# A change to a kernel

A Trainium2 kernel in raw Bass. Each change is traced through the code before it is run; then its result is given, and at the end why.

## The inputs

From the reference program:

~~~python
D_MODEL = 1024
BATCH = 1
SEQ = 512
DEPTH = 2
N_META = 16
NORM_EPS = 1e-6
SSM_D_INNER = 2 * D_MODEL
SSM_HEAD_DIM = 64
SSM_HEADS = SSM_D_INNER // SSM_HEAD_DIM
SSM_GROUPS = 4
SSM_HEADS_PER_GROUP = SSM_HEADS // SSM_GROUPS
SSM_STATE = 128
SSM_CONV = 4
SSM_CHUNK = 256
SSM_CONV_DIM = SSM_D_INNER + 2 * SSM_GROUPS * SSM_STATE
SSM_IN_DIM = SSM_D_INNER + SSM_CONV_DIM + SSM_HEADS
SB_HEAD_DIM = 64
SB_HEADS = D_MODEL // SB_HEAD_DIM
SB_WIDTH = SB_HEADS * SB_HEAD_DIM
SB_Q_BLOCK = 128
D_FF = 256 * ((8 * D_MODEL // 3 + 255) // 256)
FFN_CONV = 3
HEAD_DIM = 64
FOX_HEADS = 8
RET_HEADS = 8
FOX_WIDTH = FOX_HEADS * HEAD_DIM
RET_WIDTH = RET_HEADS * HEAD_DIM
EVEN_MIX_WIDTH = FOX_WIDTH + RET_WIDTH
FOX_Q_BLOCK = 128
RET_CHUNK = 128
EVEN_SIZES = (FOX_WIDTH, FOX_WIDTH, FOX_WIDTH, FOX_HEADS, RET_WIDTH, RET_WIDTH, RET_WIDTH, EVEN_MIX_WIDTH)
EVEN_IN = sum(EVEN_SIZES)
EVEN_SPLITS = tuple(int(v) for v in np.cumsum(EVEN_SIZES)[:-1])
NSA_HEADS = 16
def setup_inputs(seed=0):
    out = dict(first_inputs(seed))
    for name, value in second_inputs(seed + 1).items():
        if name != "x":
            out[name + "_2"] = value
    return out
def setup_inputs(seed=0):
    import zlib
    import numpy as np
    out = dict(_drawn_inputs(seed))
    spreads = {}
    factors = {'kv_norm': 4.857,
     'sb_norm': 8.0,
     'ffn_norm': 2.926,
     'ffn_conv_b': 2.876,
     'even_b_f_2': 42.352,
     'even_gn_g_2': 2.894,
     'odd_norm_g_2': 3.478,
     'odd_b_gate_2': 7.019,
     'odd_pe_k_2': 8.0,
     'odd_pe_v_2': 3.523}
    for name, (base, spread) in spreads.items():
        noise = np.random.default_rng([zlib.crc32(name.encode()), seed]).standard_normal(out[name].shape)
        drawn = base * np.exp(spread * noise) if base else spread * noise
        out[name] = jnp.asarray(drawn.astype(out[name].dtype))
    for name, factor in factors.items():
        out[name] = (out[name] * factor).astype(out[name].dtype)
    return out
~~~

## The kernel

This version passes the check below. Parts that the changes do not touch are left out, as marked.

~~~python
from contextlib import ExitStack
import numpy as np
import concourse.bass as bass
from concourse import mybir
F32 = mybir.dt.float32
ACT = mybir.ActivationFunctionType
ALU = mybir.AluOpType
AX = mybir.AxisListType
P = 128
D = 1024
KD = D // P
META = 16
S = 512
L = META + S
LH = L // 2
BANK = 512
EPS = 1e-6
GN_EPS = 1e-5
BIG = 1e30
# ... lines 20 to 22 left out
DI = 2048
# ... lines 24 to 28 left out
DH = 64
FOXH = 8
RETH = 8
NH = 16
# ... lines 33 to 35 left out
R = 4
# ... lines 37 to 40 left out
WEIGHT_GAIN = {"sbk": "kv_norm", "sbv": "kv_norm", "sbq": "sb_norm"}
def layout(fields):
    at, out = 0, {}
# ... lines 44 to 61 left out
def ssd_order():
# ... lines 63 to 78 left out
    order = [("dt", 0, 0), ("stat", 0, 0)] + projections(0) + [("dtt", 0, 0), ("z", 0, 0), ("end", 0, 0)]
# ... lines 80 to 84 left out
        last = g == GROUPS - 1
# ... lines 86 to 122 left out
TILES = [("ssd", len(SSD_M)), ("ffn0a", 22), ("down0a", 8), ("ffn0b", 22), ("down0b", 8),
# ... lines 124 to 128 left out
         ("od_vs", 4), ("od_vw", 4), ("od_z", 8), ("ck", 2), ("ck2", 1), ("cv", 2), ("cv2", 1), ("oout", 8)]
SPLIT_RUNS = [("ssd", "od_z"), ("oout", "oout")]
SBU = 3 * SBH // 2
SBW = 1360
TOP = 17.0
# ... lines 134 to 142 stand in the diff
        out[name] = at
        at += n
    return out, at
U0, N_UNITS = bases(STREAM)
M0, N_TILES = bases(TILES)
# ... lines 148 to 151 left out
for _stage, _units in STREAM:
    for _i, (_a, _b) in enumerate(SPLIT_RUNS):
# ... lines 154 to 163 left out
def build(nc, x_in, stream, down, params_in, tables_in, out):
    ctx = ExitStack()
    with ctx:
        def sb(name, shape):
            return ctx.enter_context(nc.sbuf_tensor(name, shape, F32))
# ... lines 169 to 176 left out
        def sem(name):
            if name not in sems:
                sems[name] = ctx.enter_context(nc.semaphore(name))
            return sems[name]
# ... lines 181 to 184 left out
        sq = sb("sq", [P, 2, L])
        sd = sb("sd", [P, L])
# ... lines 187 to 191 left out
        arena, arena_at = sb_at("arena", [P, ARENA])
        ident_b = ctx.enter_context(nc.sbuf_tensor("ident_b", [P, P], mybir.dt.bfloat16))
        hidden_b = ctx.enter_context(nc.sbuf_tensor("hidden_b", [P, P], mybir.dt.bfloat16))
        PS = [ctx.enter_context(nc.psum_tensor(f"PS{i}", [P, 2 * BANK], F32)) for i in range(2)]
        PC = ctx.enter_context(nc.psum_tensor("PC", [P, 2, BANK], F32))
        PD = ctx.enter_context(nc.psum_tensor("PD", [P, 2, BANK], F32))
        def prm(name, rows=P):
            at, n = PARAMS[name]
            return par[0:rows, at:at + n]
# ... lines 201 to 221 left out
        def r32(ap, first=None):
            for at, cols, t in rounded[ap.tensor.name]:
                if at == first or first is None and at <= ap.offset < at + cols:
                    return bass.AP(tensor=t, offset=ap.offset - at if at else ap.offset,
                                   ap=((cols, P),) + tuple(ap.ap)[1:])
        def split(ap, first=None):
            return r32(ap, first).bitcast(F32)
# ... lines 229 to 232 left out
        yh, yl = (arena[:, n * KD * S:(n + 1) * KD * S].rearrange("p (k l) -> p k l", k=KD) for n in range(2))
# ... lines 234 to 250 left out
        ident, ones = prm("ident"), prm("ones")
# ... lines 252 to 255 left out
        w_ready = [sem(f"w_ready{r}") for r in range(R)]
# ... lines 257 to 284 left out
        def signal(eng, *what):
            eng.drain()
            for s in what:
                eng.sem_inc(s, 1)
        def slot_of(stage, r):
            return (N0[stage] + r) % R
        def tile_wait(eng, stage, it, per, j):
            eng.wait_ge(ps_full, it * per + M0[stage] + j + 1)
# ... lines 293 to 296 left out
        def acquire(eng, stage, it, per, j):
            assert per % 2 == 0 or isinstance(it, int) and it == 0
            eng.wait_ge(free_of(stage, j), it * (per // 2) + (M0[stage] + j) // 2 + 1)
# ... lines 300 to 330 left out
        ev = carve([("q", 8, S), ("k", 8, S), ("vf", 4, S), ("vr", 4, S), ("z", 8, S), ("negc", S), ("NB", 2, S),
                    ("decay", 2, S), ("go", S), ("gd", S), ("mean", P), ("nm", 4, 4), ("rs", 4, 4), ("X", 4, 2, S),
                    ("PT", 2, 2, S)])
        def mix_pair(n):
            return n // 6, n % 6 < 3, n % 3
        def mix_parts(n):
            _, ret, part = mix_pair(n)
            tiles = ([(0, 0)], [(1, 0), (3, 384)], [(2, 0)]) if ret else ([(3, 0)], [(2, 0), (0, 384)], [(1, 0)])
            return [(a, at, S - P * a if ret else P * (a + 1)) for a, at in tiles[part]]
        def mix_s(n, e):
            return PS[n % 2][:, e * BANK:(e + 1) * BANK]
        def part_of(n):
            return 3 * (n // 6) + max(n % 6 - 3, 0), 3 * (n // 6) + min(n % 6, 3)
# ... lines 344 to 364 stand in the diff
        NORM = {n: i for i, n in enumerate(["ffn0", "sb", "ffn1", "even", "odd", "last"])}
        H_BASE = {n: 8 * i for n, i in NORM.items()}
        U_BASE = {n: 8 * i for n, i in NORM.items()}
        HI_BASE = {"ffn0": 0, "sb": 8, "ffn1": 16, "even": 24, "odd": 32}
        SQ_BASE = {"ffn0": 0, "sb": 8, "ffn1": 16, "even": 24, "odd": 40, "last": 48}
# ... lines 370 to 376 left out
        def _(sp):
            def load_stage(stage, n, first_unit=0):
# ... lines 379 to 382 left out
                def load(it, r, first):
                    if in_run:
                        h = H0[stage] + r
                        slot, ready = raw_slot(h), raw_ready[h % HS]
                        if run_start and first and r < HS:
                            sp.wait_ge(ps_full, M0[stage])
                        elif not first or h >= HS:
                            done, value = rest_done(h - 2)
                            sp.wait_ge(done, value if first else it * R + value)
                    else:
# ... lines 393 to 400 left out
                        elif stage == "cv":
                            sp.wait_ge(ps_full, M0["ck"])
                        elif before in RUN_OF:
                            sp.wait_ge(ps_full, M0[stage])
                        elif n_ >= R:
                            sp.wait_ge(ps_full, used_up(U0[stage] + r - R))
# ... lines 407 to 432 left out
            for stage, n in STREAM:
# ... lines 434 to 443 left out
                if stage == "od_vw":
                    sp.wait_ge(sem("pad2"), 1)
                    for which, (raw, moved) in enumerate((("kc", 1), ("vc", 1), ("ks", 0), ("kw", 0))):
                        sp.wait_ge(sem("odk_full"), 2 * which + 2)
                        for gg in range(NG):
                            src = odr[raw][DH * (gg % 2):DH * (gg % 2) + DH, gg // 2, :]
                            dst = od["A2"][:, which, gg, :] if moved else od["ksd" if raw == "ks" else "kwd"][:, gg, :]
                            sp.dma_start(dst[0:DH, 0:S], src).then_inc(sem("dup"), 16)
                            sp.dma_start(dst[DH:P, 0:S - moved], src[:, moved:S]).then_inc(sem("dup"), 16)
# ... lines 453 to 462 left out
        def _(pe):
# ... lines 464 to 502 left out
            def unit_ready(stage, it, r):
                if stage in RUN_OF:
                    done, value = rest_done(H0[stage] + r)
                    pe.wait_ge(done, it * R + value)
                else:
                    pe.wait_ge(w_ready[slot_of(stage, r)], 16 * it + 16 * ((N0[stage] + r) // R + 1))
# ... lines 509 to 675 left out
            neg_tri, neg_ones = prm("neg_tri"), prm("neg_ones")
            def sb_scores(u):
# ... lines 678 to 680 left out
                def part(e, a, key, n, q0, q1, start):
# ... lines 682 to 712 left out
            def sb_sums(u):
                def add(e, a, w, rhs):
# ... lines 715 to 772 left out
            def mix_scores(n):
                t, ret, part = mix_pair(n)
# ... lines 775 to 807 left out
            def fox_outputs(n):
                t, _, part = mix_pair(n)
# ... lines 810 to 823 left out
            def ret_outputs(n):
                t, _, part = mix_pair(n)
# ... lines 826 to 842 left out
            def group_mean(t, which):
# ... lines 844 to 846 left out
                mm(PD[:, 1, :], ev["mean"], ev["go"], start=True, stop=True).then_inc(sem("gm_full"), 1)
# ... lines 848 to 869 left out
            project_units("eout", 4, yl, yh, (sem("y_full"), [2 * k + 1 if k < 4 else 2 * k - 8 for k in range(KD)]))
# ... lines 871 to 884 left out
            for which, stage in enumerate(("ck", "cv")):
# ... lines 886 to 902 left out
                else:
                    for g in range(NG):
                        for hid in range(2):
                            last = mm(t[:, g * DH:(g + 1) * DH], od["h1v"][:, hid, g, :, :].rearrange("p a b -> p (a b)"),
                                      prm("wv2").rearrange("p (a m) -> p a m", a=2)[:, hid, :], start=hid == 0, stop=hid == 1)
                last.then_inc(ps_full, 1)
            pe.wait_ge(sem("od_full"), 5)
# ... lines 910 to 917 stand in the diff
                                rows = slice(DH * e, DH * e + DH)
                                c = (4 * j + a) * CB
                                last = mm(odd_s(n, e)[:, c:c + CB], od["q"][rows, 2 * t + j, a * P:(a + 1) * P],
                                          od["kcmp"][rows, t * CB:(t + 1) * CB], start=True, stop=True)
                else:
                    for m, (b, a, at, w) in enumerate(odd_tiles(n)):
                        for e in range(2):
                            rows = slice(DH * e, DH * e + DH)
                            last = mm(odd_s(n, e)[:, at:at + w], od["q"][rows, t, a * P:(a + 1) * P],
                                      od["kwd" if b else "ksd"][rows, t // 2, 0:w], start=m == 0, stop=True,
                                      skip_group_check=m > 0)
                last.then_inc(sem("ns_s"), 1)
            def odd_transposes(n):
                f, c = odd_before(n)
                pe.wait_ge(sem("ns_c0"), f)
                if ODD[n][0] == "blocks":
                    pe.wait_ge(sem("cp_full"), c + 1)
                    for a in range(4):
                        last = nc.tensor.transpose(PC[:, 0, a * P:(a + 1) * P], od_x[:, n % 4, 1, a * P:(a + 1) * P], ident)
                    last.then_inc(sem("ct_full"), 1)
                    return
# ... lines 939 to 981 stand in the diff
        def _(act):
            A = nc.scalar.activation
            act.wait_ge(loaded, 16)
            def hand_over(name, h, k, high=None):
                width = h.shape[2]
                act.wait_ge(h_upd, H_BASE[name] + k + 1)
                if high is not None:
                    A(r32(high[:, k, 0:width]), h[:, k, :], ACT.Copy, scale=gain_of(name, k)).then_inc(sem("uh_full"), 1)
# ... lines 990 to 995 left out
                else:
                    if k >= 2:
                        act.wait_ge(sem("sq_seen"), SQ_BASE[name] + k - 1)
                    A(sq[:, k % 2, 0:width], h[:, k, :], ACT.Square).then_inc(sq_full, 1)
            def deviation(name, width, tokens=False):
                pc = PC[:, :, :].rearrange("p a b -> p (a b)")
                v0 = V0 if width == L else 0
                bias = prm("eps2" if name == "even" else "eps")
# ... lines 1004 to 1015 left out
            def high_part(stage, it, r):
# ... lines 1017 to 1022 left out
                act.wait_ge(raw_ready[h % HS], it * (R // HS) * 16 + 16 * (h // HS + 1))
                if real in WEIGHT_GAIN:
                    for k in range(KD):
                        cols = slice(256 * k, 256 * k + 256)
                        last = A(r32(high_slot(h)[:, cols]), raw_slot(h)[:, cols], ACT.Copy,
                                 scale=prm(WEIGHT_GAIN[real])[:, k:k + 1])
                    last.then_inc(sem("high_full"), 1)
                else:
                    A(r32(high_slot(h)[:, 0:width]), raw_slot(h)[:, 0:width], ACT.Copy).then_inc(sem("high_full"), 1)
# ... lines 1032 to 1044 left out
            for k in range(KD):
                if k % 2 == 0:
                    act.wait_ge(sem(f"x_in{k // 2}"), 16)
                A(r32(uh[:, k, :]), hT[:, k, :], ACT.Copy, scale=prm("ssd_norm")[:, k:k + 1]).then_inc(sem("uh0_full"), 1)
                if k >= 2:
                    act.wait_ge(sem("sum_seen"), k - 1)
                A(sq[:, k % 2, :], hT[:, k, :], ACT.Square).then_inc(sem("square_full"), 1)
            high_part("ssd", 0, 1)
            def act_step(what, g, j):
# ... lines 1054 to 1056 left out
                if what == "dt":
                    act.wait_ge(sem("sum0_full"), 1)
                    A(sd[:, :], sums, ACT.Sqrt, bias=prm("eps"), scale=1.0 / D)
                    signal(act, sem("sd0_full"))
# ... lines 1061 to 1068 left out
                    signal(act, sem("sp_full"))
# ... lines 1070 to 1077 left out
                elif what == "end":
# ... lines 1079 to 1081 left out
                    A(ssd["w2"][:, 1:5, :], ssd["w2"][:, 1:5, :], ACT.Exp).then_inc(sem("w2_exp"), 1)
                    A(ssd["dC"][:, :, :], t[:, 0:160].rearrange("p (a b) -> p a b", a=5), ACT.Exp).then_inc(free, 1)
                    A(ssd["eacs"][:, 1:5, :], ssd["acsT"][:, 1:5, :], ACT.Exp).then_inc(sem("dc_full"), 1)
                elif what == "bt":
# ... lines 1086 to 1088 left out
                    signal(act, sem("btok_full"), free)
                elif what == "l0":
                    act.wait_ge(sem("l0_full"), g + 1)
                    A(ssd["L0"][0:META, :, :], ssd["L0"][0:META, :, :], ACT.Exp).then_inc(sem("l0_exp"), 1)
                elif what == "decay":
                    act.wait_ge(sem("dm_full"), HPG * g + j + 1)
                    A(decays(j), decays(j), ACT.Exp).then_inc(sem("dm_exp"), 1)
                elif what == "yt":
# ... lines 1097 to 1099 left out
                    A(sq[:, j % 2, :], x_of(g)[:, j, :], ACT.Square).then_inc(sem("gsq_full"), 1)
                elif what == "gs":
                    act.wait_ge(ps_full, M + 1)
                    A(ssd["GA"], t[:, V0:V0 + L], ACT.Sqrt, bias=prm("eps"), scale=1.0 / 512)
                    signal(act, sem("gsd_full"), free)
                elif what == "rc":
                    for q in range(4):
                        act.wait_ge(sem("y3_full"), 4 * g + q + 1)
                        A(r32(y_high(g)[:, q, :], 0), x_of(g)[:, q, :], ACT.Copy).then_inc(sem("yh_full"), 1)
# ... lines 1109 to 1115 left out
            def ffn_act(i):
                deviation(f"ffn{i}", L)
                act.wait_ge(sem("fpad"), i + 1)
                for half, part in enumerate("ab"):
                    stage = f"ffn{i}{part}"
                    n0 = DK * (2 * i + half)
                    for r in range(DK):
                        for m, raw in ((0, "rawg"), (1, "rawv")):
                            if raw_tile(i, half, r, m) >= 0:
                                tile_wait(act, stage, 0, 2 * R, 2 * r + m)
                                A(ffn[raw][:, FCONV - 1:], tile_of(stage, 2 * r + m)[:, V0:V0 + L], ACT.Copy)
                                signal(act, raw_full, free_of(stage, 2 * r + m))
                        tile_wait(act, stage, 0, 2 * R, 2 * r + 1)
# ... lines 1129 to 1142 left out
            def evacuate_v(stage, n_units, tokens, dst, done):
                tt = -(-tokens // P)
                for r in range(n_units):
                    for t in range(tt):
                        n = min(P, tokens - t * P)
                        tile_wait(act, stage, 0, 2, r * tt + t)
                        A(dst[0:n, t, 256 * r:256 * (r + 1)], tile_of(stage, r * tt + t)[0:n, 0:256], ACT.Copy,
                          scale=rstd_t[0:n, t:t + 1]).then_inc(free_of(stage, r * tt + t), 1)
                    high_next(stage, 0, r)
                signal(act, sem(done))
# ... lines 1153 to 1158 left out
            def sb_softplus(u):
                for e in range(2):
                    a_ = sbm["A"][:, e, sb_zone(u)]
                    act.wait_ge(sem("z_top"), 2 * u + e + 1)
                    A(a_, a_, ACT.Exp).then_inc(sem("z_exp"), 1)
                for e in range(2):
                    a_ = sbm["A"][:, e, sb_zone(u)]
                    act.wait_ge(sem("z_exp"), 2 * u + e + 1)
                    A(a_, a_, ACT.Ln, bias=1.0).then_inc(sem("l_full"), 1)
            def sb_weights(u):
                for e in range(2):
                    act.wait_ge(sem("c_full"), 2 * u + e + 1)
                    A(sbm["W"][:, e, sb_zone(u)], sb_z(u, e), ACT.Exp).then_inc(sem("w_exp"), 1)
            def sb_high(j):
                act.wait_ge(sem("o_full"), j + 1)
                A(r32(oh[:, j, :], 0), sb_out(j), ACT.Copy).then_inc(sem("oT_high"), 1)
# ... lines 1175 to 1195 left out
            signal(act, sem("fl_l"))
# ... lines 1197 to 1201 left out
            def silu_z(stage, z, base):
# ... lines 1203 to 1207 left out
                signal(act, sem("z_full2"))
            silu_z("ev_z", ev["z"], 0)
            nc.scalar.preload_act_table_set("natural_log_exp_and_others")
            def fox_exp(n):
                f = part_of(n)[0]
                act.wait_ge(sem("fx_x"), f + 1)
                for e in range(2):
# ... lines 1215 to 1218 left out
                    signal(act, sem("fx_e"))
            def fox_copy(n):
# ... lines 1221 to 1223 left out
                A(ev["PT"][:, n % 2, 1, 0:used], PC[:, 1, 0:used], ACT.Copy).then_inc(sem("fx_c1"), 1)
            def forget_copy(t):
                if t:
                    act.wait_ge(sem("fx_x"), 3 * t)
                for e in range(2):
                    act.wait_ge(sem("nb_ps"), 2 * t + e + 1)
                    A(ev["NB"][:, e, :], PC[:, e, :], ACT.Copy).then_inc(sem("nb_full"), 1)
            def mix_high(c, k):
                act.wait_ge(sem("y_raw"), c + 1)
                A(r32(yh[:, k, :], 0), sq[:, c % 2, 0:S], ACT.Copy).then_inc(sem("y_high"), 1)
            for n in range(MIX + 2):
# ... lines 1235 to 1241 left out
                if n % 6 == 2:
                    act.wait_ge(sem("ro_full"), t + 1)
                    A(ev["go"], PD[:, 1, :], ACT.Copy).then_inc(sem("go_full"), 1)
# ... lines 1245 to 1247 left out
                if n % 6 == 4:
                    act.wait_ge(sem("gm_full"), 2 * t + 2)
                    A(ev["go"], PD[:, 1, :], ACT.Ln, bias=prm("gn_eps")).then_inc(sem("gl_full"), 1)
                    act.wait_ge(sem("gl_full"), t + 1)
                    A(ev["go"], ev["go"], ACT.Exp, scale=-0.5).then_inc(sem("gr_full"), 1)
# ... lines 1253 to 1261 left out
            signal(act, sem("gates_full"))
# ... lines 1263 to 1268 left out
            for which, stage in enumerate(("ck", "cv")):
                for hid in range(2):
# ... lines 1271 to 1283 left out
                    signal(act, free_of(stage, hid), sem("h1_full"))
                tile_wait(act, stage + "2", 0, 2, 0)
                t = tile_of(stage + "2", 0)
                if which == 0:
                    A(od["kcmp"], t[:, 0:P], ACT.Copy)
                else:
                    act.wait_ge(sem("vbd_zero"), 1)
                    for i in range(4):
                        rows = slice(CB * i, CB * (i + 1))
                        A(od["Vbd"][rows, :, i * DH:(i + 1) * DH], t[rows, 0:256].rearrange("p (g d) -> p g d", g=NG), ACT.Copy)
                signal(act, free_of(stage + "2", 0), sem("od_full"))
# ... lines 1295 to 1312 stand in the diff
                    return
                act.wait_ge(sem("ns_t"), 2 * f + 2)
# ... lines 1315 to 1329 stand in the diff
            deviation("last", S)
        @block.vector
        def _(dve):
            V = nc.vector
            for b in range(2):
# ... lines 1335 to 1338 left out
            def take_over(name, h, k, low=None, high=None):
                width = h.shape[2]
                if low is not None:
                    dve.wait_ge(sem("uh_full"), HI_BASE[name] + k + 1)
                    V.scalar_tensor_tensor(r32(low[:, k, 0:width]), h[:, k, :], gain_of(name, k),
                                           split(high[:, k, 0:width]), ALU.mult, ALU.subtract).then_inc(u_full, 1)
                acc, squared = sd[:, 0:width], sq[:, k % 2, 0:width]
                if name == "even":
                    for n, (acc, eps) in enumerate(((sd[:, 0:S], 0.0), (sq[:, 1, 0:S], 0.0))):
# ... lines 1348 to 1352 left out
                        signal(dve, sem("sq_seen"))
                else:
# ... lines 1355 to 1359 left out
                    elif k > 1:
                        V.tensor_tensor(acc, acc, squared, ALU.add)
                        signal(dve, sem("sq_seen"))
                if k == KD - 1:
                    if name == "even":
                        V.scalar_tensor_tensor(sd[:, 0:S], sq[:, 1, 0:S], EPS, sd[:, 0:S], ALU.mult, ALU.add)
                    signal(dve, sem("total_full"))
            def inverse(name, width, tokens=False):
                dve.wait_ge(sd_full, NORM[name] + 1)
                V.reciprocal(rstd[:, 0:width], sd[:, 0:width])
                if tokens:
# ... lines 1371 to 1374 left out
                    signal(dve, sem("rstd_full"))
# ... lines 1376 to 1397 left out
            for k in range(KD):
# ... lines 1399 to 1401 left out
                V.scalar_tensor_tensor(r32(uT[:, k, :]), hT[:, k, :], prm("ssd_norm")[:, k:k + 1], split(uh[:, k, :]),
                                       ALU.mult, ALU.subtract).then_inc(sem("u0_full"), 1)
# ... lines 1404 to 1408 left out
                elif k > 1:
                    V.tensor_tensor(sd[:, :], sd[:, :], sq[:, k % 2, :], ALU.add)
                    signal(dve, sem("sum_seen"))
# ... lines 1412 to 1417 left out
            def dve_step(what, g, j):
# ... lines 1419 to 1421 left out
                if what == "dt":
# ... lines 1423 to 1431 left out
                    signal(dve, sem("dtv_full"), ps_free[dt_M % 2])
# ... lines 1433 to 1460 left out
                elif what == "z":
                    dve.wait_ge(ps_full, M + 1)
                    V.tensor_tensor(Zs[:, j, :], t[:, V0:V0 + L], rstd[:, :], ALU.mult)
                    signal(dve, sem("zraw_full"), free)
# ... lines 1465 to 1468 left out
                elif what == "dtt":
# ... lines 1470 to 1474 left out
                    signal(dve, sem("acsT_full"), free)
                elif what == "end":
                    dve.wait_ge(ps_full, M + 1)
                    V.tensor_tensor(ssd["w2"][0:META, 0, :], t[0:META, 0:32], ssd["acsT"][0:META, 0, :], ALU.subtract)
                    V.tensor_tensor(ssd["w2"][:, 1:5, :], t[:, 32:160].rearrange("p (a b) -> p a b", a=4),
                                    ssd["acsT"][:, 1:5, :], ALU.subtract).then_inc(sem("wdiff_full"), 1)
# ... lines 1481 to 1683 left out
            signal(dve, sem("tails_full"))
# ... lines 1685 to 1688 left out
            scaled("sbq", 8, sbm["qT"], L, DH ** -0.5, sem("qkv_full"),
# ... lines 1690 to 1693 left out
                    V.tensor_scalar(sbm["A"][:, e, sb_zone(u)], sb_z(u, e), TOP, None, ALU.min).then_inc(sem("z_top"), 1)
# ... lines 1695 to 1716 left out
            scaled("ev_qf", 4, ev["q"][:, 0:4, :], S, DH ** -0.5, sem("ev_full"))
# ... lines 1718 to 1729 left out
            signal(dve, sem("fl_v"), free_of("ev_f", 0))
# ... lines 1731 to 1736 left out
            signal(dve, sem("negc_full"))
# ... lines 1738 to 1745 left out
            def mix_x(n):
                t, ret, _ = mix_pair(n)
# ... lines 1748 to 1759 left out
                for e in range(2):
                    for m, (a, at, w) in enumerate(mix_parts(n)):
                        c = 2 * e + m
                        V.tensor_tensor_reduce(out=ev["X"][:, n % 4, e, at:at + w], in0=mix_s(n, e)[:, at:at + w],
                                               in1=ev["NB"][:, e, 0:w], scale=-1.0, scalar=3e38, op0=ALU.add, op1=ALU.min,
                                               accum_out=ev["nm"][:, n % 4, c:c + 1])
                signal(dve, sem("fx_x"))
            def fox_copy(n):
# ... lines 1768 to 1770 left out
                V.tensor_copy(ev["PT"][:, n % 2, 0, 0:used], PC[:, 0, 0:used]).then_inc(sem("fx_c0"), 1)
            def mix_low(c, k):
                dve.wait_ge(sem("y_high"), c + 1)
                V.tensor_tensor(r32(yl[:, k, :], 0), sq[:, c % 2, 0:S], split(yh[:, k, :], 0), ALU.subtract
                                ).then_inc(sem("y_full"), 1)
# ... lines 1776 to 1778 left out
            for n in range(MIX + 3):
# ... lines 1780 to 1784 left out
                if n % 6 == 3:
                    dve.wait_ge(sem("gm_full"), 2 * t + 1)
                    V.tensor_tensor(ev["gd"], ev["go"], PD[:, 1, :], ALU.subtract).then_inc(sem("gd_full"), 1)
                if n % 6 == 5:
                    dve.wait_ge(sem("gr_full"), t + 1)
# ... lines 1790 to 1795 left out
                if n >= 6 and n % 6 == 1:
                    dve.wait_ge(sem("fo_full"), t)
                    V.tensor_tensor(sq[:, 1, 0:S], PD[:, 0, :], ev["z"][:, t - 1, :], ALU.mult).then_inc(sem("y_raw"), 1)
# ... lines 1799 to 1806 left out
            signal(dve, sem("pad2"))
            scaled("od_q", 8, od["q"], S, DH ** -0.5, sem("od_full"))
            tile_wait(dve, "od_g", 0, 2, 0)
            for a in range(4):
                V.scalar_tensor_tensor(od["gates"][:, :, a], tile_of("od_g", 0)[:, a * 48:(a + 1) * 48], rstd_t[:, a:a + 1],
                                       prm("b_gate"), ALU.mult, ALU.add)
            signal(dve, sem("g_full"), free_of("od_g", 0))
# ... lines 1814 to 1817 left out
            scaled("od_z", 8, od["z"], S, each=sem("zs_full"),
                   then=lambda j: dve.wait_ge(sem("dup"), 16 * 8 * NG) if j == 5 else None)
            V.memset(od["Vbd"][:, :, :], 0.0)
            signal(dve, sem("vbd_zero"))
            dve.wait_ge(sem("cmp_in"), 16)
# ... lines 1823 to 1834 stand in the diff
                                    PS[n % 2].rearrange("p (e k) -> p e k", e=2)[:, :, 0:256]
                                    .rearrange("p e (j c) -> p e j c", j=2),
                                    od["cmp_bias"][:, 4 * t:4 * t + 4, :].rearrange("p (j e) c -> p e j c", j=2), ALU.add
                                    ).then_inc(sem("ns_x"), 1)
                    dve.drain()
                    X3 = X.rearrange("p (a c) -> p a c", a=16)
                    V.tensor_reduce(od["mxc"], X3, AX.X, ALU.max)
                    dve.drain()
                    V.tensor_tensor(X3, X3, od["mxc"].unsqueeze(2).to_broadcast([P, 16, CB]), ALU.subtract
                                    ).then_inc(sem("cx_full"), 1)
                    return
                if u == 0:
                    dve.wait_ge(sem("nt_full"), t + 1)
                for e in range(2):
                    for m, (_, _, at, w) in enumerate(odd_tiles(n)):
                        i = 2 * e + m
                        V.tensor_tensor_reduce(out=od_x[:, n % 4, e, at:at + w], in0=odd_s(n, e)[:, at:at + w],
                                               in1=od_table[:, t % 2, e, S - w:S], scale=-1.0, scalar=3e38, op0=ALU.add,
                                               op1=ALU.min, accum_out=od["nm"][:, n % 4, i:i + 1])
                signal(dve, sem("ns_x"))
            def odd_sum(n):
                if n >= len(ODD) or ODD[n][0] != "blocks":
                    return
                _, c = odd_before(n)
                dve.wait_ge(sem("cx_exp"), c + 1)
                V.tensor_reduce(od["rsc"], od_x[:, n % 4, 0, :].rearrange("p (a c) -> p a c", a=16), AX.X, ALU.add
                                ).then_inc(sem("cs_sum"), 1)
            for n in range(3):
# ... lines 1863 to 1885 stand in the diff
                V.scalar_tensor_tensor(uv[:, k, :], h2[:, k, :], prm("final_g")[:, k:k + 1], rstd[:, 0:S],
                                       ALU.mult, ALU.mult).then_inc(sem("out_full"), 1)
        @block.gpsimd
        def _(pool):
            G = nc.gpsimd
# ... lines 1891 to 1905 left out
            def rests(first, last, skip=0, units=None):
                names = [stage for stage, _ in STREAM if stage in RUN_OF]
                for stage in names[names.index(first):names.index(last) + 1]:
# ... lines 1909 to 1913 left out
                    def body(it, count):
                        for r in range(count):
                            pool.wait_ge(sem("high_full"), it * R + H0[stage] + r + 1)
# ... lines 1917 to 1924 left out
            def sb_later(j, e, zone):
                sp_, u_ = sbm["SP"][:, e, :], sbm["U"][:, e, :]
                pool.wait_ge(sem("sp_full2"), 6 * j + 2 * zone + e + 1)
                if zone == 0:
# ... lines 1929 to 1934 left out
                    G.tensor_tensor(u_[:, 272:416], sp_[:, 128:272], u_[:, 0:144], ALU.add).then_inc(sem("later"), 1)
                else:
                    G.tensor_copy(u_[:, 416:544], sp_[:, 432:560])
                    pool.wait_ge(sem("later"), 4 * j + e + 1)
                    G.tensor_tensor(u_[:, 544:816], sp_[:, 560:832], u_[:, 144:416], ALU.add).then_inc(sem("later"), 1)
# ... lines 1940 to 1951 left out
                        G.tensor_tensor(r, r, prm("neg_ones")[:, 0:len(parts)], ALU.pow)
# ... lines 1953 to 1959 left out
            pool.wait_ge(ps_full, M0["ck"])
# ... lines 1961 to 1970 left out
            for n, (kind, t, u) in enumerate(ODD):
                f, c = odd_before(n)
                if kind == "blocks":
                    pool.wait_ge(sem("cs_sum"), c + 1)
                    G.tensor_tensor(od["rsc"], od["rsc"], prm("neg_ones")[:, 0:16], ALU.pow)
                    pool.drain()
                    G.tensor_tensor(od["cfc"].rearrange("p (i a) -> p i a", i=4), od["rsc"].rearrange("p (i a) -> p i a", i=4),
                                    od["cg"][:, 4 * t:4 * t + 4, :], ALU.mult)
                    pool.drain()
                    G.tensor_tensor(od_x[:, n % 4, 1, :].rearrange("p (a i c) -> p i a c", a=4, i=4),
                                    od_x[:, n % 4, 0, :].rearrange("p (i a c) -> p i a c", i=4, a=4),
# ... lines 1982 to 1997 stand in the diff
                    piece(H0["oout"] + (f - 10) // PIECES, (f - 10) % PIECES)
            rests("oout", "oout", skip=HS)
TILES_PER_UNIT = {"sbv": 5, "down0a": 1, "down0b": 1, "down1a": 1, "down1b": 1, "ev_vf": 4, "ev_vr": 4, "od_vs": 4,
                  "od_vw": 4, "ck": 1, "cv": 1}
# ... lines 2002 to 2004 left out
def pack(i):
# ... lines 2006 to 2029 left out
    od = i["odd_w_in_2"][0]
# ... lines 2031 to 2042 left out
        at, n = PARAMS[name]
# ... lines 2044 to 2051 left out
    order = np.concatenate([np.arange(DI, DI + 1024), np.arange(DI)])
# ... lines 2053 to 2098 left out
    bias = np.where(ok[:, None], -slopes[None, :, None, None] * (t - c_end).astype(f)[:, None], f(-BIG))
# ... lines 2100 to 2115 left out
~~~

## The check

Each version is built for the chip and then run in the instruction-level simulator with its race detector on. The run must end, and the outputs must be finite and agree with the reference within bounds. A version can fail by a data race, a semaphore race, a deadlock, NaN or inf, wrong values, a read of memory that it has not written, or a refusal by the build. The simulator fills memory that was never written with NaN and refuses most reads of bytes that still belong to an earlier tile.

## Change 1, to the kernel above

~~~diff
--- before.py
+++ after.py
@@ -134,9 +134,15 @@
 CW = CB + 1
 A2W = 16 * CB + 32
 MIX = 24
-ODD = [part for t in range(NH // 2)
-       for part in ([("blocks", t // 2, 0)] if t % 2 == 0 else []) + [("pair", t, u) for u in range(5)]]
-ODD_TILES = [[(0, 3, 0)], [(0, 2, 0), (0, 0, 384)], [(1, 3, 0)], [(1, 2, 0), (1, 0, 384)], [(0, 1, 0), (1, 1, 256)]]
+def odd_order():
+    order = []
+    for t in range(NH // 2 + 1):
+        u = [[("pair", t, i)] if t < NH // 2 else [] for i in range(5)]
+        last = [[("outs", t - 1, i)] if t else [] for i in range(2)]
+        order += u[0] + u[1] + last[0] + u[2] + last[1] + u[3] + ([("blocks", t // 2, 0)] if t % 2 == 0 and u[0] else []) + u[4]
+    return order
+ODD = odd_order()
+ODD_TILES = [[(0, 3, 0)], [(0, 2, 0), (0, 0, 384)], [(0, 1, 0), (1, 1, 256)], [(1, 3, 0)], [(1, 2, 0), (1, 0, 384)]]
 def bases(pairs):
     at, out = 0, {}
     for name, n in pairs:
@@ -344,21 +350,23 @@
         od = carve([("q", 8, S), ("z", 8, S), ("A2", 2, NG, A2W), ("ksd", NG, S), ("kwd", NG, S), ("vs", 4, 256), ("vw", 4, 256),
                     ("gates", 48, 4), ("cmp_bias", NH, P), ("h1", 2, P), ("h1v", 2, NG, 4, CB), ("kcmp", P), ("Vbd", NG, 256),
                     ("PT", 2, 2, S), ("PTc", S), ("hb", 4), ("mxc", 16), ("rsc", 16), ("cfc", 16), ("cg", NH, 4),
-                    ("nm", 4, 4), ("rs", 4, 4)])
+                    ("nm", 4, 4), ("rs", 2, 2, 8), ("R", S)])
         od_small = 2 * 8 * S + 2 * NG * A2W + 2 * NG * S + 2 * 4 * 256 + 48 * 4
         odr = {name: arena[:, at:at + 2 * S].rearrange("p (k l) -> p k l", k=2)
                for name, at in (("kc", 14 * S), ("vc", od_small), ("ks", od_small + 2 * S), ("kw", od_small + 4 * S))}
         od_x = arena[:, 16 * S:24 * S].rearrange("p (n e c) -> p n e c", n=4, e=2)
         uT_flat = uT[:, :, :].rearrange("p k l -> p (k l)")
         od_table = uT_flat[:, 0:4 * S].rearrange("p (n e c) -> p n e c", n=2, e=2)
-        od_diag = uT_flat[:, 4 * S:8 * S].rearrange("p (n e m c) -> p n e m c", n=4, e=2, m=2)
         def odd_before(n):
-            pairs = sum(kind == "pair" for kind, _, _ in ODD[:n])
-            return pairs, n - pairs
+            return tuple(sum(kind == of for kind, _, _ in ODD[:n]) for of in ("pair", "blocks"))
         def odd_tiles(n):
             return [(b, a, at, P * (a + 1)) for b, a, at in ODD_TILES[ODD[n][2]]]
+        def odd_sums(t, b, a, e):
+            return od["rs"][:, t % 2, b, 2 * a + e:2 * a + e + 1]
+        def odd_slot(n):
+            return (M0["oout"] + (n + len(ODD)) % 2) % 2 if n >= len(ODD) - 2 else n % 2
         def odd_s(n, e):
-            return PS[n % 2][:, e * BANK:(e + 1) * BANK]
+            return PS[odd_slot(n)][:, e * BANK:(e + 1) * BANK]
         h2 = hT[:, :, META:L]
         uv = uT[:, :, 0:S]
         ffn = carve([("act", DK, L), ("acth", DK, L), ("rawg", FCONV - 1 + L), ("rawv", FCONV - 1 + L), ("cg", L), ("cvv", L)])
@@ -910,8 +918,17 @@
             def odd_scores(n):
                 kind, t, u = ODD[n]
                 if n >= 2:
-                    pe.wait_ge(sem("ns_x"), n - 1)
-                if kind == "blocks":
+                    pe.wait_ge(sem("ns_x"), n - 1 if n < len(ODD) - 2 else len(ODD) - 2)
+                if kind == "outs":
+                    pe.wait_ge(sem("ng_full"), 2 * t + u + 1)
+                    for a in range(4):
+                        for e in range(2):
+                            last = mm(odd_s(n, 0)[DH * e:DH * e + DH, a * P:(a + 1) * P],
+                                      odd_sums(t, u, a, e).to_broadcast([P, DH]), ident, start=True, stop=True)
+                    if u == 0:
+                        pe.wait_ge(sem("cpt_full"), t // 2 + 1)
+                        last = mm(odd_s(n, 1), od["Vbd"][:, t // 2, P * (t % 2):P * (t % 2) + P], od["PTc"], start=True, stop=True)
+                elif kind == "blocks":
                     for j in range(2):
                         for a in range(4):
                             for e in range(2):
@@ -939,43 +956,40 @@
                 pe.wait_ge(sem("ns_c1"), f)
                 pe.wait_ge(sem("cpt_full"), c)
                 for e in range(2):
-                    pe.wait_ge(sem("ns_p"), 2 * f + e + 1)
-                    for m, (_, a, at, w) in enumerate(odd_tiles(n)):
-                        for k in range(at, at + w, P):
-                            last = mm(PC[:, e, k:k + P], od_x[:, n % 4, e, k:k + P], od_diag[:, f % 4, e, m, :],
-                                      start=True, stop=True)
+                    pe.wait_ge(sem("ns_e"), 2 * f + e + 1)
+                    for k in range(0, S, P):
+                        last = nc.tensor.transpose(PC[:, e, k:k + P], od_x[:, n % 4, e, k:k + P], ident)
                     last.then_inc(sem("ns_t"), 1)
             def odd_outputs(n):
                 _, t, u = ODD[n]
                 f, _ = odd_before(n)
                 g = t // 2
-                if u == 0:
-                    if t >= 2:
-                        pe.wait_ge(sem("ny_raw"), t - 1)
-                    pe.wait_ge(sem("cpt_full"), g + 1)
-                    mm(PD[:, t % 2, :], od["Vbd"][:, g, P * (t % 2):P * (t % 2) + P], od["PTc"], start=True, stop=True)
+                if u in (0, 2) and t:
+                    pe.wait_ge(sem("no_read"), 2 * t - 1 + u // 2)
                 pe.wait_ge(sem("ns_c0"), f + 1)
                 pe.wait_ge(sem("ns_c1"), f + 1)
                 for branch, a, at, w in odd_tiles(n):
                     for b in range(a + 1):
                         for e in range(2):
-                            last = mm(PD[DH * e:DH * e + DH, t % 2, a * P:(a + 1) * P],
+                            last = mm(PD[DH * e:DH * e + DH, branch, a * P:(a + 1) * P],
                                       od["vw" if branch else "vs"][:, b, g * DH:(g + 1) * DH],
-                                      od["PT"][:, f % 2, e, at + b * P:at + (b + 1) * P], start=False, stop=True,
+                                      od["PT"][:, f % 2, e, at + b * P:at + (b + 1) * P],
+                                      start=b == 0 and (a == 3 and branch == 0 or a == 1 and branch == 1), stop=True,
                                       skip_group_check=True)
-                if u == 4:
+                if u in (2, 4):
                     last.then_inc(sem("no_full"), 1)
             for n in range(2):
                 acquire(pe, "oout", 0, 2, n)
             for n in range(3):
                 odd_scores(n)
             for n in range(len(ODD) + 1):
-                if n < len(ODD):
+                if n < len(ODD) and ODD[n][0] != "outs":
                     odd_transposes(n)
                 if n + 3 < len(ODD):
                     odd_scores(n + 3)
                 if n and ODD[n - 1][0] == "pair":
                     odd_outputs(n - 1)
+            pe.wait_ge(sem("ns_x"), len(ODD) - 1)
             project_units("oout", 4, yl, yh, (sem("y_full"), 8))
             stats("last", S)
         @block.scalar
@@ -1295,18 +1309,28 @@
             nc.scalar.preload_act_table_set("natural_log_exp_and_others")
             def odd_exp(n):
                 f, c = odd_before(n)
+                if ODD[n][0] == "outs":
+                    if ODD[n][2] == 0:
+                        act.wait_ge(sem("ns_s"), n + 1)
+                        A(sd[:, 0:S], odd_s(n, 0), ACT.Copy).then_inc(sem("ns_r"), 1)
+                    return
                 if ODD[n][0] == "blocks":
                     act.wait_ge(sem("cx_full"), c + 1)
                     A(od_x[:, n % 4, 0, :], od_x[:, n % 4, 0, :], ACT.Exp).then_inc(sem("cx_exp"), 1)
                     return
                 act.wait_ge(sem("ns_x"), n + 1)
+                t, u = ODD[n][1:]
+                if u == 0 and t >= 2:
+                    act.wait_ge(sem("ns_s"), ODD.index(("outs", t - 2, 1)) + 1)
                 for e in range(2):
-                    for m, (_, _, at, w) in enumerate(odd_tiles(n)):
+                    for m, (b, a, at, w) in enumerate(odd_tiles(n)):
                         x, i = od_x[:, n % 4, e, at:at + w], 2 * e + m
-                        A(x, x, ACT.Exp, bias=od["nm"][:, n % 4, i:i + 1], scale=-1.0, accum_out=od["rs"][:, n % 4, i:i + 1])
+                        A(x, x, ACT.Exp, bias=od["nm"][:, n % 4, i:i + 1], scale=-1.0, accum_out=odd_sums(t, b, a, e))
                     signal(act, sem("ns_e"))
             def odd_copy(n):
                 f, c = odd_before(n)
+                if ODD[n][0] == "outs":
+                    return
                 if ODD[n][0] == "blocks":
                     act.wait_ge(sem("ct_full"), c + 1)
                     A(od["PTc"], PC[:, 0, :], ACT.Copy).then_inc(sem("cpt_full"), 1)
@@ -1315,15 +1339,15 @@
                 A(od["PT"][:, f % 2, 1, :], PC[:, 1, :], ACT.Copy).then_inc(sem("ns_c1"), 1)
             for n in range(3):
                 odd_exp(n)
-            for n in range(len(ODD) + 3):
+            for n in range(len(ODD)):
                 if n < len(ODD):
                     odd_copy(n)
                 if n + 3 < len(ODD):
                     odd_exp(n + 3)
-                if n >= 3 and ODD[n - 3][0] == "pair" and ODD[n - 3][2] == 4:
-                    t = ODD[n - 3][1]
+                if n < len(ODD) and ODD[n][0] == "outs" and ODD[n][2]:
+                    t = ODD[n][1]
                     act.wait_ge(sem("ny_raw"), t + 1)
-                    A(r32(yh[:, t, :], 0), sq[:, t % 2, 0:S], ACT.Copy).then_inc(sem("ny_high"), 1)
+                    A(r32(yh[:, t, :], 0), sq[:, 0, 0:S], ACT.Copy).then_inc(sem("ny_high"), 1)
                 if n in (8, 10):
                     high_part("oout", 0, n // 2 - 4)
             watch("oout", 8, 2, lambda k: hand_over("last", h2, k))
@@ -1823,12 +1847,22 @@
             def odd_x(n):
                 kind, t, u = ODD[n]
                 dve.wait_ge(sem("ns_s"), n + 1)
-                if n >= 4:
-                    f, c = odd_before(n - 4)
-                    if ODD[n - 4][0] == "blocks":
-                        dve.wait_ge(sem("ct_full"), c + 1)
+                if kind == "outs":
+                    dve.wait_ge(sem("no_full"), 2 * t + u + 1)
+                    if u == 0 and t:
+                        dve.wait_ge(sem("y_full"), 8 + t)
+                    if u == 0:
+                        dve.wait_ge(sem("ns_r"), t + 1)
                     else:
-                        dve.wait_ge(sem("ns_t"), 2 * f + 2)
+                        V.tensor_copy(od["R"], odd_s(n, 0))
+                        dve.drain()
+                    last = V.tensor_tensor(sq[:, u, 0:S], PD[:, u, :], od["R"] if u else sd[:, 0:S], ALU.mult)
+                    last.then_inc(sem("no_read"), 1)
+                    if u == 0:
+                        dve.drain()
+                        last = V.tensor_tensor(sq[:, 0, 0:S], sq[:, 0, 0:S], odd_s(n, 1), ALU.add)
+                    signal(dve, sem("ns_x"))
+                    return
                 if kind == "blocks":
                     X = od_x[:, n % 4, 0, :]
                     V.tensor_tensor(X.rearrange("p (j e c) -> p e j c", j=2, e=2),
@@ -1863,23 +1897,16 @@
                 odd_x(n)
             odd_sum(0)
             dve.wait_ge(sem("z_full2"), 2)
-            for n in range(len(ODD) + 4):
-                if n < len(ODD) and ODD[n][0] == "pair":
+            for n in range(len(ODD)):
+                if ODD[n][0] == "pair":
                     f, _ = odd_before(n)
                     dve.wait_ge(sem("ns_t"), 2 * f + 1)
                     V.tensor_copy(od["PT"][:, f % 2, 0, :], PC[:, 0, :]).then_inc(sem("ns_c0"), 1)
-                if n + 3 < len(ODD):
+                if n + 3 < len(ODD) - 2:
                     odd_x(n + 3)
                 odd_sum(n + 2)
-                if n >= 2 and n - 2 < len(ODD) and ODD[n - 2][0] == "pair" and ODD[n - 2][2] == 4:
-                    t = ODD[n - 2][1]
-                    dve.wait_ge(sem("no_full"), t + 1)
-                    V.tensor_tensor(sq[:, t % 2, 0:S], PD[:, t % 2, :], od["z"][:, t, :], ALU.mult).then_inc(sem("ny_raw"), 1)
-                if n >= 4 and n - 4 < len(ODD) and ODD[n - 4][0] == "pair" and ODD[n - 4][2] == 4:
-                    t = ODD[n - 4][1]
-                    dve.wait_ge(sem("ny_high"), t + 1)
-                    V.tensor_tensor(r32(yl[:, t, :], 0), sq[:, t % 2, 0:S], split(yh[:, t, :], 0), ALU.subtract
-                                    ).then_inc(sem("y_full"), 1)
+            for n in range(len(ODD) - 2, len(ODD)):
+                odd_x(n)
             residual("oout", "last", h2)
             inverse("last", S)
             for k in range(KD):
@@ -1982,16 +2009,25 @@
                                     od["cfc"].rearrange("p (i a) -> p i a", i=4).unsqueeze(3).to_broadcast([P, 4, 4, CB]),
                                     ALU.mult).then_inc(sem("cp_full"), 1)
                     continue
-                for e in range(2):
-                    pool.wait_ge(sem("ns_e"), 2 * f + e + 1)
-                    tiles = odd_tiles(n)
-                    r = od["rs"][:, n % 4, 2 * e:2 * e + len(tiles)]
-                    G.tensor_tensor(r, r, prm("neg_ones")[:, 0:len(tiles)], ALU.pow)
+                if kind == "outs":
+                    if u:
+                        pool.wait_ge(sem("ns_x"), n + 1)
+                        y = sq[:, 0, 0:S]
+                        G.tensor_tensor(y, y, sq[:, 1, 0:S], ALU.add)
+                        pool.drain()
+                        G.tensor_tensor(y, y, od["z"][:, t, :], ALU.mult).then_inc(sem("ny_raw"), 1)
+                        pool.wait_ge(sem("ny_high"), t + 1)
+                        G.tensor_tensor(r32(yl[:, t, :], 0), y, split(yh[:, t, :], 0), ALU.subtract).then_inc(sem("y_full"), 1)
+                    continue
+                if u in (2, 4):
+                    pool.wait_ge(sem("ns_e"), 2 * f + 2)
+                    b = u // 2 - 1
+                    r = od["rs"][:, t % 2, b, :]
+                    G.tensor_tensor(r, r, prm("neg_ones")[:, 0:8], ALU.pow)
                     pool.drain()
-                    for m, (b, a, _, _) in enumerate(tiles):
-                        gate = od["gates"][:, 3 * (2 * t + e) + 1 + b, a:a + 1]
-                        last = G.tensor_scalar(od_diag[:, f % 4, e, m, :], ident, r[:, m:m + 1], gate, ALU.mult, ALU.mult)
-                    last.then_inc(sem("ns_p"), 1)
+                    gate = od["gates"][:, 6 * t:6 * t + 6, :].rearrange("p (e b) a -> p b a e", e=2)[:, 1 + b, :, :]
+                    r = r.rearrange("p (a e) -> p a e", a=4)
+                    G.tensor_tensor(r, r, gate, ALU.mult).then_inc(sem("ng_full"), 1)
                 if u == 4 and t + 2 < NH // 2:
                     odd_tables(t + 2)
                 if 10 <= f < 10 + HS * PIECES:
~~~

### Trace

1. The hunks, in order.
 - `ODD` becomes 60 entries (40 pair, 4 blocks, 16 outs), and `ODD_TILES` is permuted.
 - `rs` grows to 2x2x8, `R` is added and `od_diag` is dropped. `odd_sums` and `odd_slot` are new.
 - PE: outs scores go into PS. Plain transposes go into PC. PD is indexed by branch. `no_read` and `ng_full` are new, and there is a final `ns_x` wait.
 - ACT: an outs copy into `sd` increments `ns_r`. Row sums go to `rs`, with a wait before reuse. `ny_high` moves.
 - DVE: the `ns_t` wait before reuse of `od_x` is removed. Outs multiply PD by `sd` (u=0) or `R` (u=1) into `sq`.
 - Pool: the reciprocal and gate run per branch. Pool also does the `sq` sum, the z product and the low part.

2. The order by hand.
 - t=0 gives u0..u3 at 0..3, blocks at 4, u4 at 5.
 - t=1: 6, 7, outs(0,0)=8, u2=9, outs(0,1)=10, u3=11, u4=12.
 - t=2: 13, 14, outs(1,0)=15, 16, outs(1,1)=17, 18, blocks=19, u4=20.
 - t=7: 51, 52, outs(6,0)=53, 54, outs(6,1)=55, 56, 57. Then outs(7,0)=58 and outs(7,1)=59.

3. Is each row sum finished before its gate? Branch 0 tiles are a=3 (u0), a=2 and a=0 (u1), a=1 (u2). Branch 1 tiles are a=1 (u2), a=3 (u3), a=2 and a=0 (u4). Pool gates b=0 at u=2 and b=1 at u=4 after `ns_e >= 2 * f + 2`, which covers all of these. The gate view gives row 6t+3e+1+b at [a,e], the old `3 * (2 * t + e) + 1 + b`. `r` is laid out as 2a+e, which matches. `neg_ones` is already read 16 wide.

4. Is a zero-step stationary operand numerically right? `odd_sums(...).to_broadcast([P, DH])` against `ident` gives out[m,q] = rs[q] on the 64 rows of head e. Each (a,e) matmul stands alone with `start=True`, so clearing the bank's written bits loses nothing. The compressed product goes to the other bank of the slot.

5. PD's written bits. u0 starts bank 0 with a=3, b=0. Both e issue a start, e=0 on quadrants 0-1 and e=1 on quadrants 2-3. The skill's PSUM page makes the clear per bank and quadrant, so the two do not hurt each other. a=2, 0, 1 follow without start: first write overwrites, later b adds. Bank 1 is started by a=1 in u2, before u3 and u4.

6. PD reuse. PE at u0 of t waits `no_read >= 2t-1`, DVE's read of bank 0 for t-1. At u2 it waits 2t, the bank 1 read. DVE waits `no_full` 2t+1 (u2 done) and 2t+2 (u4 done). For t=1, output 6 runs in PE trip 7. It needs `odd_x(8)`, in DVE trip 5, whose scores are PE trip 5 and whose `no_full` 1 came in PE trip 3. There is no cycle.

7. The removed guard on `od_x`: can `odd_x(n+3)` overwrite slot (n-1)%4 while PE still transposes n-1? DVE first waits `ns_s >= n+4`. That increment sits on the last matmul of `odd_scores(n+3)`, issued after `odd_transposes(n-1)`. The tensor-engine page of the skill says matmuls complete in program order, so even e=1 is finished. With n=8 (outs), the write of 11 into slot 3 follows transposes(7). The blocks case, n-1=4, is covered likewise.

8. `rs` reuse. ACT at u0, t=2 (n=13) waits `ns_s >= 11`, the scores of outs(0,1), which read both the gated sums and, through `ng_full`, Pool's work. `nm` reuse follows the same PE chain through `ns_e`.

9. PTc has one buffer. Blocks 19 rewrites it after `ct_full` 2, which PE increments after scores(15), the last reader for g=0. Outs(0,0) waits `cpt_full` 1 in PE trip 5. ACT's copy of 4 needs only PE trip 4.

10. `sq`, `sd` and `R`.
 - DVE at outs(t,0) waits `y_full >= 8 + t`, so Pool's final read of `sq[:,0]` for t-1 is over, and `sq[:,1]` with it.
 - ACT writes `sd` after `ns_s`. PE scores n waited `ns_x` n-1, so DVE's previous `sd` read is done.
 - DVE waits `ns_r` before reading either PS bank of that slot, so ACT and DVE do not collide.
 - `R` is copied, drained, then read, and each multiply has one PSUM input.

11. Pool's new operands. `sq` is SBUF, ordered by `ns_x`. `od["z"]` was completed under `z_full2`, which DVE waits for before `odd_x(10)`, so `ns_x` 11 carries it. `yl` lies over `z` and `yh` over `q`. Row t is replaced only after the z product, and after every score using q[t], blocks included. Pool drains between dependent operations, or, before the low part, waits `ny_high`.

12. Deadlock at a middle trip. Pool at 17 waits `ny_high` 2. ACT trip 17 first does `odd_exp(20)`, needing DVE `odd_x(20)` and PE scores(20), whose guard is `ns_x` 19. None needs Pool's entry 17. Pool then reaches blocks 19, before PE transposes 19. `odd_sum(19)` falls in DVE trip 17, after `odd_x(19)`.

13. The end. Scores(58) in PE trip 55 wait `ng_full` 15 (Pool 54) and `ns_x` 58. ACT copies 58, then serves `ny_high` 7. Pool moves to 57 and gives `ng_full` 16, which scores(59) in trip 56 need. DVE stops its regular calls at 57, copies PC for 56 and 57, then does 58 and 59 on `no_full` 15 and 16. Pool gives `ny_raw` 8, ACT trip 59 answers and `y_full` reaches 16.

14. Does `project_units` overwrite slot 59 too soon? `odd_slot` gives 58 the first tile's slot, and PE waits `ns_x` 59 for it. The second tile's slot needs `ns_x` 60. If tile 0 finishes before tile 1 begins, its k=7 input needs `y_full` 16, which follows `ns_x` 60. An interleaved order would race, and the body of `project_units` is left out.

15. Space. `od` grows by 16+512 floats, 2112 bytes. Adding the printed fields, with NG=4 and CB=32, gives about 26,600 floats against about 26,270 for `ev`. `ARENA` and the SSD layout are left out, so no total can be formed. `odd_tables` is also unseen. Its call still follows `ns_e` of u4, hence DVE's last table read.

16. Weighing. No printed line shows a fault. The riskiest access is the unguarded reuse of `od_x`, closed by `dve.wait_ge(sem("ns_s"), n + 1)` with PE's completion order. What remains is the unseen tile order in `project_units` and the arena bound. The forecast is that the version passes.

Verdict before the run: it passes the check (chance of passing: 80 in 100).

### Result

The version passed the check. It also gave the right result on a Trainium2 chip.

## Why change 1 passed

A near version failed with a data race:

~~~text
RaceCondition: Single-core race (core 0)
READ(arena) without proper synchronization with prior op WRITE(arena) which is Pool instruction #744, but this READ is only synchronized with Pool instructions through #742.
Prior Instruction I-24973 :  PL TensorTensor out=[dt.float32@arena_set+26060:[[30864, 128], [1, 8]]] in=[dt.float32@arena_set+26060:[[30864, 128], [1, 8]], dt.float32@arena_set+18696:[[30864, 128], [1, 4], [12, 2]]] op=AluOpType.mult  update:S[gr_full]++1
[cut]
~~~

From that version to this one:

~~~diff
--- before.py
+++ after.py
@@ -364,6 +364,8 @@
         def odd_sums(t, b, a, e):
             return od["rs"][:, t % 2, b, 2 * a + e:2 * a + e + 1]
+        def odd_slot(n):
+            return (M0["oout"] + (n + len(ODD)) % 2) % 2 if n >= len(ODD) - 2 else n % 2
         def odd_s(n, e):
-            return PS[n % 2][:, e * BANK:(e + 1) * BANK]
+            return PS[odd_slot(n)][:, e * BANK:(e + 1) * BANK]
         h2 = hT[:, :, META:L]
         uv = uT[:, :, 0:S]
@@ -917,7 +919,7 @@
                 kind, t, u = ODD[n]
                 if n >= 2:
-                    pe.wait_ge(sem("ns_x"), n - 1)
+                    pe.wait_ge(sem("ns_x"), n - 1 if n < len(ODD) - 2 else len(ODD) - 2)
                 if kind == "outs":
-                    pe.wait_ge(sem("gr_full"), 2 * t + u + 1)
+                    pe.wait_ge(sem("ng_full"), 2 * t + u + 1)
                     for a in range(4):
                         for e in range(2):
@@ -988,4 +990,5 @@
                 if n and ODD[n - 1][0] == "pair":
                     odd_outputs(n - 1)
+            pe.wait_ge(sem("ns_x"), len(ODD) - 1)
             project_units("oout", 4, yl, yh, (sem("y_full"), 8))
             stats("last", S)
@@ -1900,7 +1903,9 @@
                     dve.wait_ge(sem("ns_t"), 2 * f + 1)
                     V.tensor_copy(od["PT"][:, f % 2, 0, :], PC[:, 0, :]).then_inc(sem("ns_c0"), 1)
-                if n + 3 < len(ODD):
+                if n + 3 < len(ODD) - 2:
                     odd_x(n + 3)
                 odd_sum(n + 2)
+            for n in range(len(ODD) - 2, len(ODD)):
+                odd_x(n)
             residual("oout", "last", h2)
             inverse("last", S)
@@ -2023,5 +2028,5 @@
                     gate = od["gates"][:, 6 * t:6 * t + 6, :].rearrange("p (e b) a -> p b a e", e=2)[:, 1 + b, :, :]
                     r = r.rearrange("p (a e) -> p a e", a=4)
-                    G.tensor_tensor(r, r, gate, ALU.mult).then_inc(sem("gr_full"), 1)
+                    G.tensor_tensor(r, r, gate, ALU.mult).then_inc(sem("ng_full"), 1)
                 if u == 4 and t + 2 < NH // 2:
                     odd_tables(t + 2)
~~~

`odd_sums` is gated in place by Pool and then read by PE in the outs scores, so PE's wait for `2 * t + u + 1` must count only Pool's multiplies. `pe.wait_ge(sem("ng_full"), 2 * t + u + 1)`, paired with Pool's `.then_inc(sem("ng_full"), 1)`, does that. In the printed code the name appears nowhere else.

`sem(name)` returns the same semaphore whenever a name repeats. The near version used `gr_full`, which ACT already increments in the even stage with `A(ev["go"], ev["go"], ACT.Exp, scale=-0.5).then_inc(sem("gr_full"), 1)`. With `MIX = 24` that happens once per six parts, so four times. PE's waits for 1 to 4 were already met, and later ones ran four Pool increments early.

The message fits. Its write is I-24973, a Pool multiply of 8 elements at +26060 that increments `gr_full`. Summing the carve puts `rs` at 26052 and `gates` at 18688. The offsets 26060 and 18696 therefore mean b=1 at t=0, whose reader is outs(0,1), waiting for only 2. That reader is likely the PE matmul, since the message does not name it. The rule comes from the code and the message: a shared counter does not give the order meant if another producer has already raised it and the wait values leave those increments out.

The near version would also hang later (not run): `odd_x(59)` in DVE trip 56 waits for `no_full` 16, which needs the PC copy of trip 57. The final DVE loop prevents that.

The trace in hindsight. Steps 3, 8 and 13 carry the `rs` handover and count `ng_full` correctly: 15 from entry 54 and 16 from entry 57. They assume the counter starts at zero, and no step checks that the new name is unused elsewhere, which is exactly what the near version broke. Step 13 does close the hang at the end. Step 16 names `od_x` as the riskiest access, while the near run points to `rs`.

Step 14 rested on the left-out body of `project_units`, and the pass settles that order for the simulator. Step 15's space doubt also closes: the message's row pitch is 30864 floats, against 26,596 for `od`. The unseen `odd_tables` raised no fault in the run.

To carry over. When a change adds a handover on a semaphore fetched by name, search the whole kernel for that name and add up what earlier stages leave in it before trusting the new wait values.
